# A change to a kernel

A Trainium2 kernel in Tile. Each change is traced through the code before it is run; then its result is given, and at the end why.

## The inputs

From the reference program:

~~~python
D_MODEL = 1024
BATCH = 1
SEQ = 2048
DEPTH = 1
D_MIX = D_MODEL
D_CONV = D_MIX // 2
CONV_GROUPS = 8
CONV_WIDTH = 3
D_DELTA = D_MIX - D_CONV
DN_HEADS = 4
DN_HEAD_DIM = D_DELTA // DN_HEADS
DN_CONV_WIDTH = 4
DN_CHUNK = 64
N_GROUPS = 4
EXPERTS_PER_GROUP = 8
N_EXPERTS = N_GROUPS * EXPERTS_PER_GROUP
TOP_K = 2
D_EXPERT = D_MODEL // 4
MOE_BLOCK = 128
LN_EPS = 1e-5
RMS_EPS = 1e-6
DEEP_ALPHA = (2 * DEPTH) ** 0.25
DEEP_BETA = (8 * DEPTH) ** -0.25
IN_SPLITS = [D_CONV, D_CONV, D_CONV, 3 * D_DELTA, D_DELTA, DN_HEADS, DN_HEADS]
D_IN = sum(IN_SPLITS)
kernel_name = "hymba_conv_gdn_hiermoe_deepnorm_adaln"
_drawn_inputs = setup_inputs
def setup_inputs(seed: int = 0) -> dict:
    key = jax.random.key(seed)
    ks = jax.random.split(key, 24)
    f32 = jnp.float32
    nrm = lambda k, shape, s: jax.random.normal(k, shape, f32) * s
    dt = jnp.exp(jax.random.uniform(ks[10], (DEPTH, DN_HEADS), f32, math.log(1e-3), math.log(1e-1)))
    return {
        "x": nrm(ks[0], (BATCH, SEQ, D_MODEL), 1.0),
        "c": nrm(ks[1], (BATCH, D_MODEL), 1.0),
        "w_ada": nrm(ks[2], (DEPTH, D_MODEL, 6 * D_MODEL), D_MODEL ** -0.5),
        "b_ada": nrm(ks[3], (DEPTH, 6 * D_MODEL), 0.01),
        "w_in": nrm(ks[4], (DEPTH, D_MODEL, D_IN), D_MODEL ** -0.5),
        "conv_w": nrm(ks[5], (DEPTH, CONV_WIDTH, D_CONV), CONV_WIDTH ** -0.5),
        "conv_norm_w": 1.0 + nrm(ks[6], (DEPTH, D_CONV), 0.01),
        "dn_conv_w": nrm(ks[7], (DEPTH, DN_CONV_WIDTH, 3 * D_DELTA), DN_CONV_WIDTH ** -0.5),
        "dn_A_log": jnp.log(jax.random.uniform(ks[8], (DEPTH, DN_HEADS), f32, 1.0, 16.0)),
        "dn_dt_bias": dt + jnp.log(-jnp.expm1(-dt)),
        "dn_norm_w": 1.0 + nrm(ks[9], (DEPTH, DN_HEAD_DIM), 0.01),
        "w_out": nrm(ks[11], (DEPTH, D_MIX, D_MODEL), D_MIX ** -0.5 * DEEP_BETA),
        "ln1_g": 1.0 + nrm(ks[12], (DEPTH, D_MODEL), 0.01),
        "ln1_b": nrm(ks[13], (DEPTH, D_MODEL), 0.01),
        "w_grp": nrm(ks[14], (DEPTH, D_MODEL, N_GROUPS), D_MODEL ** -0.5),
        "b_grp": nrm(ks[15], (DEPTH, N_GROUPS), 0.01),
        "w_exp": nrm(ks[16], (DEPTH, D_MODEL, N_EXPERTS), D_MODEL ** -0.5),
        "b_exp": nrm(ks[17], (DEPTH, N_EXPERTS), 0.01),
        "w_gate": nrm(ks[18], (DEPTH, N_EXPERTS, D_MODEL, D_EXPERT), D_MODEL ** -0.5),
        "w_up": nrm(ks[19], (DEPTH, N_EXPERTS, D_MODEL, D_EXPERT), D_MODEL ** -0.5),
        "w_down": nrm(ks[20], (DEPTH, N_EXPERTS, D_EXPERT, D_MODEL), D_EXPERT ** -0.5 * DEEP_BETA),
        "ln2_g": 1.0 + nrm(ks[21], (DEPTH, D_MODEL), 0.01),
        "ln2_b": nrm(ks[22], (DEPTH, D_MODEL), 0.01),
    }
def setup_inputs(seed=0):
    import zlib
    import numpy as np
    out = dict(_drawn_inputs(seed))
    spreads = {}
    factors = {'b_ada': 3.171,
     'conv_norm_w': 8.0,
     'dn_norm_w': 8.0,
     'ln1_g': 3.837,
     'ln1_b': 3.66,
     'b_grp': 33.462,
     'b_exp': 8.0,
     'ln2_g': 30.684,
     'ln2_b': 31.103}
    for name, (base, spread) in spreads.items():
        noise = np.random.default_rng([zlib.crc32(name.encode()), seed]).standard_normal(out[name].shape)
        drawn = base * np.exp(spread * noise) if base else spread * noise
        out[name] = __import__('jax').numpy.asarray(drawn.astype(out[name].dtype))
    for name, factor in factors.items():
        out[name] = (out[name] * factor).astype(out[name].dtype)
    return out
~~~

## The kernel

This version passes the check below. Parts that the changes do not touch are left out, as marked.

~~~python
from contextlib import ExitStack
import numpy as np
import concourse.bacc as bacc
import concourse.bass as bass
import concourse.tile as tile
from concourse import mybir
from concourse.bass_utils import run_bass_kernel_spmd
F32 = mybir.dt.float32
F32R = mybir.dt.float32r
I32 = mybir.dt.int32
U32 = mybir.dt.uint32
BF = mybir.dt.bfloat16
AF = mybir.ActivationFunctionType
OP = mybir.AluOpType
PSUM = bass.MemoryType.PSUM
DRAM = bass.MemoryType.DRAM
P = 128
D = 1024
SEQ = 2048
KD = D // P
# ... lines 21 to 39 left out
def dram(ap, offset, dims):
    return bass.AP(tensor=ap.tensor, offset=ap.offset + offset, ap=[list(d) for d in dims])
class Layer:
    def __init__(self, tc, ctx, I, out):
        self.tc, self.nc, self.I, self.out = tc, tc.nc, I, out
        self.ctx = ctx
        p = self.pool
        self.const = p(name="const", bufs=1)
# ... lines 48 to 64 stand in the diff
        self.mixc = p(name="mixc", bufs=1)
        self.small = p(name="small", bufs=4)
    def t16(self, shape, dt=F32, name="b16"):
        return self.big.tile(shape, dt, tag="b16", name=name)
    def t4(self, shape=(P, 1024), dt=F32, name="w4"):
        return self.wp.tile(list(shape), dt, tag="w4", name=name)
    def raw4(self, shape, name="raw"):
        return self.rawp.tile(list(shape), F32, tag="raw", name=name)
    def t2(self, shape=(P, 512), dt=F32, name="m2"):
        return self.mid.tile(list(shape), dt, tag="m2", name=name)
    def p2(self, shape=(P, 512), dt=F32, name="p2"):
        return self.pm.tile(list(shape), dt, tag="p2", name=name)
    def acc(self, name="acc"):
        return self.pacc.tile([P, 512], F32, tag="acc", name=name)
    def gps(self, name="gps"):
        return self.pgd.tile([P, 512], F32, tag="gps", name=name)
    def rsqrt(self, out, x, shape, tag="rs"):
        i = self.small.tile(list(shape), I32, tag=tag + "i", name="rsi")
        t = self.small.tile(list(shape), F32, tag=tag + "t", name="rst")
        for _ in self.newton(out, x, i, t):
            pass
    def newton(self, out, x, i, t):
# ... lines 87 to 91 left out
        for _ in range(3):
# ... lines 93 to 98 left out
    def consts(self):
        nc, c = self.nc, self.const
        mk = lambda n, s=(P, P), dt=F32: self.mixc.tile(list(s), dt, name=n)
        self.ident = c.tile([P, P], F32, name="ident")
        self.U = mk("U")
        self.ones = c.tile([P, P], F32, name="ones")
        bon = self.t2((P, P), name="bon")
# ... lines 106 to 109 left out
        nc.vector.memset(self.ones, 1.0)
        one = self.ones
        def sel(out, in_, pattern, op, base, cm):
            g.affine_select(out, in_, pattern=pattern, compare_op=op, fill=0.0, base=base, channel_multiplier=cm)
        sel(self.ident, one, [[1, P]], OP.is_equal, 0, -1)
        sel(self.U, one, [[1, P]], OP.is_ge, 0, -1)
        lst = self.t2((P, P), name="lst")
# ... lines 117 to 131 left out
    def columns(self, rows):
        nc = self.nc
        n = sum(k for _, _, k in rows)
        t = self.t2((P, P), name="rows_in")
        o = 0
        for ap, off, k in rows:
            self.load(t[o:o + k], dram(ap, off, [[P, k], [1, P]]))
            o += k
        ps = self.prt.tile([P, 512], F32, tag="rt", name="cols")
        nc.tensor.transpose(ps[:, 0:n], t[0:n], self.ident[0:n, 0:n])
        return ps
    def load_small(self):
        nc, I, c = self.nc, self.I, self.const
        ps = self.columns([(I["c"], 0, KD), (I["b_ada"], 0, 16)])
# ... lines 146 to 149 left out
    def load_small2(self):
        nc, I, c = self.nc, self.I, self.const
# ... lines 152 to 155 left out
        ps = self.columns([(I["dn_conv_w"], 0, 48), (I["conv_w"], 0, 12), (I["conv_norm_w"], 0, 4), (I["dn_norm_w"], 0, 1)])
# ... lines 157 to 161 left out
        self.ba_raw = self.mixc.tile([P, KD, 8], F32, name="ba_raw")
        self.load(self.ba_raw, dram(I["w_in"], 3584, [[3592, P], [P * 3592, KD], [1, 8]]))
        self.alog = c.tile([P, H], F32, name="alog")
        self.load(self.alog, dram(I["dn_A_log"], 0, [[0, P], [1, H]]))
        self.dtb = c.tile([P, H], F32, name="dtb")
        self.load(self.dtb, dram(I["dn_dt_bias"], 0, [[0, P], [1, H]]))
    def ada_load(self, p):
        w = {}
        for k in range(0, KD, 2):
            for sec in range(2):
                t = w[sec, k] = self.t2((P, 2, 256), name="ada_w")
                self.load(t, dram(self.I["w_ada"], k * P * 6144 + sec * D + p * 256, [[6144, P], [P * 6144, 2], [1, 256]]))
        return w
    def ada_part(self, p, w):
        nc, v = self.nc, self.nc.vector
        acc = self.xp.tile([P, 2, 256], F32, tag="x", name="ada_acc")
        for k in range(KD):
            sc = self.cact[:, k:k + 1]
            for sec in range(2):
                x = w[sec, k - k % 2][:, k % 2]
                if k == 0:
                    v.tensor_scalar(acc[:, sec], x, sc, None, op0=OP.mult)
                else:
                    v.scalar_tensor_tensor(acc[:, sec], x, sc, acc[:, sec], op0=OP.mult, op1=OP.add)
        ps = self.prt.tile([P, 512], F32, tag="rt", name="mod_ps")
        for j in range(4):
            nc.tensor.matmul(ps[:, j:j + 1], acc[:, j // 2, j % 2 * P:(j % 2 + 1) * P], self.ones[:, 0:1], start=True, stop=True)
# ... lines 189 to 192 left out
    def begin(self):
        nc = self.nc
        self.mod1 = self.const.tile([P, 16], F32, name="mod1")
        self.x0 = [self.t16([P, 4, D], name="x0") for _ in range(2)]
# ... lines 197 to 200 left out
        for p in range(4):
            for q in self.qs:
                if p == 0:
                    self.wq.append(self.load_w(self.wlist[q], keep=self.load))
                c = slice(p * 256, p * 256 + 256)
                self.load(self.x0[q][:, :, c], dram(self.I["x"], 4 * q * P * D + p * 256, [[D, P], [P * D, 4], [1, 256]]))
            if p == 2:
                self.load_small2()
            after = self.ada_load(p + 1) if p < 3 else None
            if p == 0:
                self.wq.append(self.load_w(self.wlist[2], keep=self.load))
                for w in self.wq:
                    for q in self.qs:
                        if len(self.begun) < BEGIN:
                            self.begun[id(w), q] = self.acc() if len(self.begun) < 3 else self.gps("acc2")
# ... lines 216 to 218 left out
            ada = after
# ... lines 220 to 226 left out
        for x in h:
            for _ in x:
                pass
        self.wq.append(self.load_w(self.wlist[3], keep=self.load))
    def product(self, ps, w, q, k):
        for n, (a, b) in enumerate(((w[0], self.hhi), (w[0], self.hlo), (w[1], self.hhi))):
            self.nc.tensor.matmul(ps, a[:, k, :], b[q][:, k, :], start=k + n == 0, stop=k == KD - 1 and n == 2)
    def ada_rest(self):
        nc, I = self.nc, self.I
        for sec in range(4):
            for n in range(2):
                c0 = 2048 + sec * D + n * 512
                acc = self.adp.tile([P, 512], F32, tag="acc", bufs=1, name="ada2_acc")
                for k in range(KD):
                    w = self.adp.tile([P, 512], F32, tag="w", name="ada2_w")
                    ld = nc.sync.dma_start(w, I["w_ada"][0, k * P:(k + 1) * P, c0:c0 + 512])
                    self.tc.keep_in_program_order(ld)
                    sc = self.cact[:, k:k + 1]
                    if k == 0:
                        nc.vector.tensor_scalar(acc, w, sc, None, op0=OP.mult)
                    else:
                        nc.vector.scalar_tensor_tensor(acc, w, sc, acc, op0=OP.mult, op1=OP.add)
                    yield
                yield
                b = self.adp.tile([1, 512], F32, tag="w", name="ada2_b")
                nc.sync.dma_start(b, dram(I["b_ada"], c0, [[1, 1], [1, 512]]))
                ps = self.gps("ada2_ps")
                nc.tensor.matmul(ps[0:1, :], self.ones[:, 0:1], acc, start=True, stop=True)
                nc.vector.tensor_tensor(b, ps[0:1, :], b, op=OP.add)
                nc.sync.dma_start(dram(self.d_mod, sec * D + n * 512, [[1, 1], [1, 512]]), b)
                yield
    def make_h(self, q):
# ... lines 259 to 263 left out
        for p in range(4):
            if first:
                x = self.x0[q][:, :, p * 256:p * 256 + 256]
            else:
                x = self.xp.tile([P, 4, 256], F32, tag="x", name="x_in")
                nc.sync.dma_start(x, dram(self.I["x"], 4 * q * P * D + p * 256, [[D, P], [P * D, 4], [1, 256]]))
            pt = []
            for d in range(2):
                ps = self.gps("xT") if first else self.acc("xT")
                for i in range(4):
                    nc.tensor.transpose(ps[:, i * P:(i + 1) * P], x[:, i, d * P:(d + 1) * P], self.ident)
                pt.append(ps)
            if first:
                yield
            for i, ps in enumerate(pt):
                d = 2 * p + i
                h = self.p2(name="hst")
# ... lines 281 to 288 left out
    def load_w(self, c0, n=P, keep=None):
        nc = self.nc
        raw = self.raw4((P, KD, n))
        (nc.sync.dma_start if keep is None else keep)(raw, dram(self.I["w_in"], c0, [[3592, P], [P * 3592, KD], [1, n]]))
        hi = self.t4((P, KD, n), F32R, name="w_hi")
        nc.scalar.activation(hi, raw, AF.Copy)
        lo = self.t4((P, KD, n), F32R, name="w_lo")
        (nc.vector if keep is None else nc.gpsimd).tensor_tensor(lo, raw, hi.bitcast(F32), op=OP.subtract)
        return hi, lo
    def next_w(self, c0):
        w = self.wq.pop(0) if self.wq else self.load_w(c0)
        assert self.wlist.pop(0) == c0
        if self.wlist and not self.wq:
            self.wq.append(self.load_w(self.wlist[0]))
        return w
    def proj(self, w, q):
        ps = self.begun.pop((id(w), q), None)
        if ps is None:
            ps = self.acc()
# ... lines 308 to 315 left out
    def beta_weights(self):
        nc, c = self.nc, self.const
        raw = self.ba_raw
# ... lines 319 to 323 left out
    def beta_gate(self, half):
# ... lines 325 to 327 left out
        st = self.ba_st
# ... lines 329 to 375 left out
    def qkv_tile(self, j):
        nc = self.nc
        w = self.next_w(1536 + j * P)
        for q in self.qs:
            ps = yield from self.proj(w, q)
            st = self.stg.tile([P, 516], F32, tag="st", name="st4")
# ... lines 382 to 404 left out
    def conv_group(self, j):
# ... lines 406 to 409 left out
        for q in self.qs:
# ... lines 411 to 414 left out
            st = self.stg.tile([P, 516], F32, tag="st", name="st3")
# ... lines 416 to 459 left out
    def gdn_a(self, ci):
# ... lines 461 to 465 left out
        for h in range(H):
            nc.tensor.transpose(pk[:, h * P:(h + 1) * P], kT[:, h], self.ident)
        for h in range(H):
            nc.tensor.transpose(pq[:, h * P:(h + 1) * P], qT[:, h], self.ident)
        ke = self.t2((P, H, P), name="ke")
# ... lines 471 to 489 left out
        for h in range(H):
            nc.tensor.transpose(pv[:, h * P:(h + 1) * P], vT[:, h], self.ident)
# ... lines 492 to 496 left out
        for i, gg in enumerate((self.ghi.bitcast(F32), self.glo)):
            gu = self.t2((P, H, P), F32R, name="gu")
            nc.gpsimd.tensor_tensor(gu, self.U[:, None, :].to_broadcast([P, H, P]),
                                    gg[:, ci, :, None].to_broadcast([P, H, P]), op=OP.mult)
            nc.tensor.matmul(pd, self.Lst, gu.rearrange("p h c -> p (h c)"), start=i == 0, stop=i == 1)
        gam = self.t2((P, H, P), name="gam")
# ... lines 503 to 517 left out
    def heads_of(self, src, ci):
        grp, c8 = divmod(ci, 8)
        return dram(src[grp], c8 * H * P * P, [[P, P], [P * P, H], [1, P]])
    def zero_blocks(self):
        nc = self.nc
        z = self.t2(name="zeros")
        nc.gpsimd.memset(z, 0.0)
        for t in self.d_T:
            self.tc.keep_in_program_order(
                nc.sync.dma_start(dram(t, 0, [[4096, P], [512, 8], [1, 512]]), z[:, None, :].to_broadcast([P, 8, 512])))
    def gdn_inv(self, grp):
        nc = self.nc
        Nd = self.invp.tile([P, 32, 32], F32, tag="inv", name="Nd")
        blocks = lambda t, d: dram(t[grp], d * 32 * (P + 1), [[P * P, 32], [P, 32], [1, 32]])
        for d in range(4):
            nc.sync.dma_start(Nd[32 * d:32 * d + 32], blocks(self.d_N, d))
        T = self.invp.tile([P, 32, 32], F32, tag="inv", name="Tinv")
# ... lines 535 to 537 left out
        tmp = self.t2((P, 256), name="tmpinv")
        for i in range(31, 0, -1):
            n = 32 - i
            a = Nd[:, 0:i, i:i + 1].to_broadcast([P, i, n])
            b = T[:, i:i + 1, i:32].to_broadcast([P, i, n])
# ... lines 543 to 548 left out
        for _ in range(3):
            yield
        blk = lambda t, d: t[32 * d:32 * d + 32]
        for sd, fields in enumerate((((Nd, 2), (T, 3), (Nd, 0), (T, 2)), ((Nd, 0), (T, 1), (Nd, 1), (T, 3)))):
            for f, (t, d) in enumerate(fields):
                nc.gpsimd.dma_start(dram(self.d_op[grp], sd * 32 * 4096 + f * 32, [[128, 32], [4096, 32], [1, 32]]), blk(t, d))
# ... lines 555 to 558 left out
        self.bdn, self.bdz = (self.invp.tile([P, 2, 4, P], F32, tag="inv", name=n) for n in ("bdn", "bdz"))
        for t in (self.bdn, self.bdz):
            nc.gpsimd.memset(t, 0.0)
    def gdn_merge(self, c0):
# ... lines 563 to 567 left out
        at = lambda t, gg, row, col, n: dram(t, (g0 + gg) * P * P + row * P + col, [[P, n], [2 * P * P, 4], [1, n]])
        n1, n2 = self.bdn[:, 0], self.bdn[:, 1]
        z1, z2 = self.bdz[:, 0], self.bdz[:, 1]
        op = self.t2((P, 4, 4, 32), name="inv_op")
        for o, gg, pr in quarter:
            nc.sync.dma_start(op[o:o + 32], dram(self.d_op[grp], (1 - pr) * 32 * 4096 + (g0 + gg) * 128, [[4096, 32], [256, 4], [1, 128]]))
# ... lines 574 to 579 left out
        xt = self.t2((P, 2, 4, 64), name="inv_xt")
# ... lines 581 to 592 left out
        t = self.t2((P, 2, 4, 32), name="inv_t")
# ... lines 594 to 619 left out
    def gdn_b(self, ci):
# ... lines 621 to 623 left out
        def ld(src, name):
            t = self.t2((P, H, P), name=name)
            nc.sync.dma_start(t, src[ci])
            return t
        T = self.t2((P, H, P), name="Tm")
# ... lines 629 to 678 left out
        sz = self.t2((P, H, P), name="szb")
        q, off = divmod(ci, 4)
        nc.sync.dma_start(sz, dram(self.szT[q], off * P, [[QW, P], [P * QW, H], [1, P]]))
        yield
        pT = self.gps("oT")
        for h in range(H):
            nc.tensor.transpose(pT[:, h * P:(h + 1) * P], o[:, h], self.ident)
        nc.vector.scalar_tensor_tensor(fl(sz), pT, self.dnw, fl(sz), op0=OP.mult, op1=OP.mult)
        nc.sync.dma_start(dram(self.yT[q], 4 * P * QW + off * P, [[QW, P], [P * QW, H], [1, P]]), sz)
        yield
    def scratch(self):
# ... lines 690 to 695 left out
        self.d_mod = mk("d_mod", (4, D))
# ... lines 697 to 702 left out
    def row(self, t, ap, off):
        return self.nc.sync.dma_start(t, dram(ap, off, [[0, P], [1, D]]))
    def mix_setup(self):
        nc, I = self.nc, self.I
        g, v = nc.gpsimd, nc.vector
        rows = self.t16([P, 4, D], name="rows")
        lg, lb, s2, h2 = (rows[:, i] for i in range(4))
# ... lines 710 to 715 stand in the diff
            v.scalar_tensor_tensor(s2, s2, 1.0, lg, op0=OP.add, op1=OP.mult)
            g.tensor_tensor(h2, h2, t, op=OP.add)
            self.nc.scalar.activation(lg, lg, AF.Copy, scale=ALPHA)
            self.nc.scalar.activation(lb, lb, AF.Copy, scale=ALPHA)
        return fold
    def load_wout(self):
        nc, I = self.nc, self.I
        g1 = self.xp.tile([P, D], F32, tag="x", name="gate1")
        self.row(g1, self.d_mod, 0)
        self.wo = []
        for n in range(2):
# ... lines 727 to 729 left out
            for k in range(0, KD, 2):
                r = self.raw4((P, 2, 512), name="wo_raw")
                nc.sync.dma_start(r, dram(I["w_out"], k * P * D + n * 512, [[D, P], [P * D, 2], [1, 512]]))
                nc.gpsimd.tensor_tensor(r, r, g1[:, None, c].to_broadcast([P, 2, 512]), op=OP.mult)
# ... lines 734 to 736 left out
            self.wo.append((hi, lo))
            while not self.second:
                yield
    def router_consts(self):
        nc, I, c = self.nc, self.I, self.mixc
        self.wr = c.tile([P, KD, 40], F32, name="wr")
        self.br = c.tile([P, 40], F32, name="br")
        nc.vector.memset(self.wr[:, :, 4:8], 0.0)
        nc.vector.memset(self.br[:, 4:8], -3.0e38)
        for a, n, w, b in ((0, 4, "w_grp", "b_grp"), (8, 32, "w_exp", "b_exp")):
            self.tc.keep_in_program_order(nc.sync.dma_start(self.wr[:, :, a:a + n], dram(I[w], 0, [[n, P], [n * P, KD], [1, n]])))
            self.tc.keep_in_program_order(nc.sync.dma_start(self.br[:, a:a + n], dram(I[b], 0, [[0, P], [1, n]])))
# ... lines 749 to 755 left out
        nc.gpsimd.affine_select(self.Us, self.ones, pattern=[[1, P]], compare_op=OP.is_gt, fill=0.0, base=0, channel_multiplier=-1)
# ... lines 757 to 759 left out
        b = self.t2((1, 2, 16), I32, name="bits_i")
# ... lines 761 to 764 left out
        self.entries = []
        e = self.t2((P, 512), I32, name="none")
        nc.gpsimd.memset(e, NONE)
        nc.sync.dma_start(dram(self.d_list, 0, [[2048, P], [512, 4], [1, 512]]), e[:, None, :].to_broadcast([P, 4, 512]))
    def mix_load(self, t):
        nc = self.nc
        q, off = divmod(t, 4)
        raw = self.raw4((P, KD, P), name="y_raw")
        nc.sync.dma_start(raw, dram(self.yT[q], off * P, [[QW, P], [P * QW, KD], [1, P]]))
        x = self.xp.tile([P, D], F32, tag="x", name="x_t")
        nc.sync.dma_start(x, self.I["x"][0, t * P:(t + 1) * P, :])
        hi = self.t4((P, KD, P), F32R, name="y_hi")
        nc.scalar.activation(hi, raw, AF.Copy)
        lo = self.t4((P, KD, P), F32R, name="y_lo")
        nc.vector.tensor_tensor(lo, raw, hi.bitcast(F32), op=OP.subtract)
        self.ready[t] = hi, lo, x
    def mix_tile(self, t):
# ... lines 782 to 786 left out
        slots = ((0, 7), (1, 3)) if t % 2 else ((1, 1), (1, 5)) if 0 < t < NT - 2 else ((0, 3), (0, 7), (1, 3))
        for n in range(2):
            ps = self.acc("mix")
# ... lines 790 to 795 left out
            self.mix_sum(t, n, ps, x)
# ... lines 797 to 802 left out
        self.finish_x(t, x)
        def logits():
            self.logits(t, h)
            self.finish(t, h)
        self.later.append(logits)
        if t % 2:
            self.later += [lambda: self.route(t - 1), lambda: self.rank(t - 1)]
        if t == 0:
            self.later.insert(0, self.router_bias)
    def mix_product(self, ps, hi, lo, n, k):
        for i, (a, b) in enumerate(((hi, 0), (hi, 1), (lo, 0))):
            self.nc.tensor.matmul(ps, a[:, k, :], self.wo[n][b][:, k, :], start=k + i == 0, stop=k == KD - 1 and i == 2)
    def stats(self, t):
        sm = lambda n, w=1: self.small.tile([P, w], F32, tag="n_" + n, bufs=2, name=n)
        self.st_ = sm("st", 2), sm("nm"), sm("ssq"), sm("ve"), sm("hv"), sm("t"), self.small.tile([P, 1], I32, tag="n_i", bufs=2, name="rsi")
    def mix_sum(self, t, n, ps, x):
        xs = x[:, n * 512:(n + 1) * 512]
        self.nc.vector.scalar_tensor_tensor(xs, xs, ALPHA, ps, op0=OP.mult, op1=OP.add, accum_out=self.st_[0][:, n:n + 1])
    def center(self, t, x, lo, h, parts=1):
        nc, v = self.nc, self.nc.vector
        st, nm, ssq = self.st_[:3]
        v.tensor_scalar(nm, st[:, 0:1], st[:, 1:2], -1.0 / D, op0=OP.add, op1=OP.mult)
# ... lines 825 to 828 left out
    def ln_root(self, t):
# ... lines 830 to 838 left out
        for _ in range(3):
            v.scalar_tensor_tensor(w, rs, hv, rs, op0=OP.mult, op1=OP.mult)
            v.scalar_tensor_tensor(rs, w, 1.5, rs, op0=OP.add, op1=OP.mult)
    def finish(self, t, h):
        self.nc.vector.scalar_tensor_tensor(h, h, self.roots[:, t:t + 1], self.B2, op0=OP.mult, op1=OP.add)
        self.nc.sync.dma_start(self.d_h2[t * P:(t + 1) * P, :], h)
    def finish_x(self, t, x):
        v = self.nc.vector
        v.scalar_tensor_tensor(x, x, self.means[t], self.Ga, op0=OP.add, op1=OP.mult)
        v.scalar_tensor_tensor(x, x, self.roots[:, t:t + 1], self.Ba, op0=OP.mult, op1=OP.add)
        self.nc.sync.dma_start(self.d_xa[t * P:(t + 1) * P, :], x)
    def last_tile(self):
        nc, v, t = self.nc, self.nc.vector, NT - 1
        hi, lo, x = self.ready.pop(t)
        x0, h0 = self.last
        assert not self.later
# ... lines 855 to 884 stand in the diff
        self.route(t, 1)
        self.rank_count(t, 1)
        self.rank_sums(1)
        self.rank_place(t, 1)
# ... lines 889 to 900 stand in the diff
        o = t % 2 * 40
        self.products_sum(self.pl[:, o:o + 40], self.products_turn(h))
    def products_turn(self, h):
        nc = self.nc
        hT = []
        for n in range(2):
            ps = self.acc("hT")
            for i in range(4):
                nc.tensor.transpose(ps[:, i * P:(i + 1) * P], h[:, (4 * n + i) * P:(4 * n + i + 1) * P], self.ident)
            s = self.p2(name="hTs")
            nc.scalar.activation(s, ps, AF.Copy)
            hT.append(s)
        return hT
    def products_sum(self, out, hT):
        for k in range(KD):
            self.nc.tensor.matmul(out, hT[k // 4][:, (k % 4) * P:(k % 4 + 1) * P], self.wr[:, k, :], start=k == 0, stop=k == KD - 1)
    def route(self, t, w=2):
        nc = self.nc
        v = nc.vector
        pl = self.pl
        X = mybir.AxisListType.X
        tl = lambda n, s, dt=F32: self.small.tile([P] + list(s), dt, tag="r_" + n, bufs=2 if n in ("ent", "pi", "ge", "d", "ew") else 1, name=n)
        sm = self.rs_ = lambda n, s, dt=F32: tl(n, (2,) + tuple(s[1:]), dt)[:, 0:w]
        lg = sm("lg", (2, 40))
        for j in range(w):
            v.scalar_tensor_tensor(lg[:, j], pl[:, 40 * j:40 * j + 40], self.roots[:, t + j:t + j + 1], self.br, op0=OP.mult, op1=OP.add)
# ... lines 927 to 938 left out
        v.tensor_tensor(oh, self.iota[:, None, 0:4].to_broadcast([P, w, 4]), gi[:, :, None].to_broadcast([P, w, 4]), op=OP.is_equal)
        t84 = sm("t84", (2, 8, 4))
        for j in range(w):
            v.tensor_tensor(t84[:, j], lg[:, j, 8:40].rearrange("p (g e) -> p e g", g=4), oh[:, j, None, :].to_broadcast([P, 8, 4]), op=OP.mult)
        el = sm("el", (2, 8))
        v.tensor_reduce(el, t84, axis=X, op=OP.add)
# ... lines 945 to 954 left out
        for j in range(w):
            nc.gpsimd.tensor_copy(ent[:, j, :, 0], self.tok[:, t + j, 0:1].to_broadcast([P, 2]))
# ... lines 957 to 963 left out
    def rank(self, t):
        self.rank_count(t)
        self.rank_sums()
        self.rank_place(t)
    def rank_count(self, t, w=2):
        v, sm = self.nc.vector, self.rs_
        ge = sm("ge", (2, 2))
        v.tensor_copy(ge, self.j8[:, :, 0:2])
        v.scalar_tensor_tensor(ge, ge, float(NG), self.gi[:, :, None].to_broadcast([P, w, 2]), op0=OP.mult, op1=OP.add)
        o = sm("o", (2, 2, 32))
        for j in range(w):
            v.tensor_tensor(o[:, j], self.iota[:, None, :].to_broadcast([P, 2, 32]), ge[:, j, :, None].to_broadcast([P, 2, 32]), op=OP.is_equal)
        ob = sm("ob", (2, 32), BF)
        v.tensor_tensor(ob, o[:, :, 0], o[:, :, 1], op=OP.add)
        self.picks = ge, o, ob
    def rank_sums(self, w=2):
        pr, ob, mm = self.pl[:, 128:224], self.picks[2], self.nc.tensor.matmul
        mm(pr[:, 0:32], self.Us, ob[:, 0], start=True, stop=True)
        if w == 2:
            mm(pr[:, 32:64], self.ob, ob[:, 0], start=True, stop=False)
            mm(pr[:, 32:64], self.Us, ob[:, 1], start=False, stop=True)
        mm(pr[:, 64:96], self.ob, ob[:, 0], start=True, stop=w == 1)
        if w == 2:
            mm(pr[:, 64:96], self.ob, ob[:, 1], start=False, stop=True)
    def rank_place(self, t, w=2):
        nc, v, sm, ent, pr = self.nc, self.nc.vector, self.rs_, self.ent, self.pl[:, 128:224]
        ge, o, ob = self.picks
        rk = sm("rk", (2, 32))
        v.tensor_tensor(rk, pr[:, 0:32 * w].rearrange("p (j c) -> p j c", j=w), self.base[:, None, :].to_broadcast([P, w, 32]), op=OP.add)
        v.tensor_tensor(self.base, self.base, pr[:, 64:96], op=OP.add)
        for j in range(w):
            v.tensor_tensor(o[:, j], o[:, j], rk[:, j, None, :].to_broadcast([P, 2, 32]), op=OP.mult)
        pos = sm("pos", (2, 2))
        v.tensor_reduce(pos, o, axis=mybir.AxisListType.X, op=OP.add)
        v.scalar_tensor_tensor(pos, ge, float(SEQ), pos, op0=OP.mult, op1=OP.add)
        pi = sm("pi", (2, 2), I32)
        self.chain.append(v.tensor_copy(pi, pos))
        for j in range(w):
            for k in range(2):
                i = nc.gpsimd.indirect_dma_start(out=self.d_list, out_offset=bass.IndirectOffsetOnAxis(ap=pi[:, j, k:k + 1], axis=0),
                                                 in_=ent[:, j, k, :], in_offset=None)
                self.apart(i, self.entries)
    def apart(self, i, others):
        for j in others:
            self.tc.declare_no_dep(i.ins, j.ins, reason="places of their own")
        others.append(i)
    def after(self, i, others):
        for j in others:
# ... lines 1012 to 1022 stand in the diff
        self.pk = p(name="pk", bufs=1, space=PSUM)
    def load_up(self, e):
# ... lines 1025 to 1031 stand in the diff
    def load_first(self):
        nc, I = self.nc, self.I
        self.w_up, self.w_dn, self.raw_up, self.raw_dn = {}, {}, {}, {}
        r = self.t16([P, KD, 512], name="gu_raw0")
        for i, w in enumerate(("w_gate", "w_up")):
            nc.sync.dma_start(r[:, :, i * DE:(i + 1) * DE], dram(I[w], 0, [[DE, P], [P * DE, KD], [1, DE]]))
        self.raw_up[0] = [r[:, k:k + 2] for k in range(0, KD, 2)]
        self.raw_up[1] = []
        for k in range(KD):
            r = self.t2((P, 1, 512), name="gu_raw1")
            for i, w in enumerate(("w_gate", "w_up")):
# ... lines 1043 to 1049 stand in the diff
        nc = self.nc
        hi = self.t16([P, KD, 512], F32R, name="gu_hi")
        lo = self.t16([P, KD, 512], F32R, name="gu_lo")
        self.w_up[e] = hi, lo
        raw = self.raw_up.pop(e)
        n = KD // len(raw)
        for k, r in enumerate(raw):
# ... lines 1057 to 1068 left out
    def gather(self, idx, hr):
        return self.nc.gpsimd.indirect_dma_start(out=hr, out_offset=None, in_=self.d_h2,
                                                 in_offset=bass.IndirectOffsetOnAxis(ap=idx[:, 0:1], axis=0),
                                                 bounds_check=SEQ - 1, oob_is_err=False)
    def blank(self, t):
        self.nc.scalar.activation(t, self.ones[:, None, :].to_broadcast([P, KD, P]), AF.Copy, scale=0.0)
    def turn(self, hr):
        for k in range(KD):
            self.nc.tensor.transpose(self.pTs[k // 4][:, k % 4], hr[:, k * P:(k + 1) * P], self.ident)
# ... lines 1078 to 1095 left out
    def hidden(self, ps, idx):
        nc = self.nc
        h = self.hp.tile([P, DE], F32, tag="hid", name="hid", bufs=2)
# ... lines 1099 to 1104 left out
    def hidden_turn(self, h):
        for k in range(2):
            self.nc.tensor.transpose(self.phs[:, k], h[:, k * P:(k + 1) * P], self.ident)
    def hidden_turned(self):
        nc, ps = self.nc, self.phs
# ... lines 1110 to 1112 left out
        nc.vector.tensor_tensor(lo, ps, hi.bitcast(F32), op=OP.subtract)
# ... lines 1114 to 1129 left out
    def scatter(self, y, idx, e=None):
        i = self.nc.gpsimd.indirect_dma_start(out=self.d_xa, out_offset=bass.IndirectOffsetOnAxis(ap=idx[:, 0:1], axis=0),
                                              in_=y, in_offset=None, bounds_check=SEQ - 1, oob_is_err=False, compute_op=OP.add)
        if e is not None:
# ... lines 1134 to 1136 left out
            self.scatters.append((e, i))
    def moe(self):
# ... lines 1139 to 1145 left out
        nc.vector.tensor_reduce(sets, two, axis=mybir.AxisListType.X, op=OP.add)
# ... lines 1147 to 1164 left out
        hr = [self.hrp.tile([P, D], F32, tag="hr", name="hr") for _ in range(2)]
        for t in hr + second:
            self.blank(t)
        idx = []
        for j in range(2):
            t = mc.tile([P, NE, 4], I32, name=f"idx{j}")
            idx.append(t)
# ... lines 1172 to 1181 stand in the diff
        pd = lambda e, j: [pds[(4 * e + 2 * j + n) % 3] for n in range(2)]
        def fetch(e, j):
            rows[e, j] = r = second[e % 2] if j else hr[e] if e < 2 else self.hrp.tile([P, D], F32, tag="hr", name="hr")
# ... lines 1185 to 1191 stand in the diff
            entries(j, 6, NE, self.entries + first)
        self.after(self.row(self.gate2, self.d_mod, 3 * D), first)
        self.load_up(3)
        def turned(e, j):
            xT[e, j] = self.turned(self.pTs)
        def act(e, j):
# ... lines 1198 to 1211 left out
        for e in range(NE):
# ... lines 1213 to 1216 left out
            if e + 2 < NE:
                self.load_down(e + 2)
            if e + 4 < NE:
                self.load_up(e + 4)
# ... lines 1221 to 1224 left out
            if e < last:
                gate_up(e, 0)
                for _ in range(3):
# ... lines 1228 to 1235 left out
                for _ in su:
                    pass
# ... lines 1238 to 1249 left out
            for _ in sd:
                pass
# ... lines 1252 to 1275 left out
    def overflow_plan(self):
        nc, mc = self.nc, self.mc
        v = nc.vector
        X = mybir.AxisListType.X
# ... lines 1280 to 1292 left out
        v.tensor_tensor(mt, self.base[:, :, None].to_broadcast([P, 32, 14]),
                        thr[:, None, :].to_broadcast([P, 32, 14]), op=OP.is_gt)
        yield
        v.tensor_reduce(ov, mt, axis=X, op=OP.add)
# ... lines 1297 to 1306 left out
        for n in range(2):
            c = slice(16 * n, 16 * n + 16)
            v.tensor_tensor(me, a[:, None, :].to_broadcast([P, 16, 32]), io[:, c, None].to_broadcast([P, 16, 32]), op=OP.is_le)
            yield
            v.tensor_reduce(eb[:, c], me, axis=X, op=OP.add)
            yield
            v.tensor_tensor(me, me, ov[:, None, :].to_broadcast([P, 16, 32]), op=OP.mult)
            yield
            v.tensor_reduce(pb[:, c], me, axis=X, op=OP.add)
# ... lines 1316 to 1330 left out
    def overflow(self):
        nc, tc, mc = self.nc, self.tc, self.mc
        most = mc.tile([1, 1], F32, name="most")
        nc.vector.tensor_reduce(most, self.base[0:1, :], axis=mybir.AxisListType.X, op=OP.max)
        some = mc.tile([1, 1], I32, name="some")
        nc.vector.tensor_scalar(some, most, 2.0 * P, None, op0=OP.is_gt)
        n = nc.values_load(some[0:1, 0:1], min_val=0, max_val=1)
        with tc.For_i(0, n, 1):
            for _ in self.overflow_plan():
                pass
            self.overflow_blocks()
    def overflow_blocks(self):
        nc, tc, I, g = self.nc, self.tc, self.I, self.nc.gpsimd
        n = nc.values_load(self.nov[0:1, 0:1], min_val=0, max_val=32)
        def rows(out, src, idx):
            g.indirect_dma_start(out=out, out_offset=None, in_=src, in_offset=bass.IndirectOffsetOnAxis(ap=idx, axis=0))
        with tc.For_i(0, n, 1):
            it = self.hp.tile([P, 2, KD], I32, tag="ovi", name="ovi", bufs=1)
            g.tensor_tensor(it[:, 0], self.koff, self.plan[:, 1, 0:1].to_broadcast([P, KD]), op=OP.add)
# ... lines 1350 to 1357 stand in the diff
            for k in range(2):
                rows(raw[2][:, k], dram(I["w_down"], 0, [[D, NE * DE], [1, D]]), it[:, 1, k:k + 1])
            self.raw_up["ov"], self.raw_dn["ov"] = [r[:, k:k + 2] for r in raw[:2] for k in (0, 2)], raw[2]
            for parts in (self.split_up("ov"), self.split_down("ov")):
                for _ in parts:
                    pass
            hr = self.yp.tile([P, D], F32, tag="y", name="ov_hr")
            self.blank(hr)
            self.gather(ent, hr)
            self.gate_up(self.turned(self.turn(hr)), self.w_up["ov"], self.pgs[0])
            hT = self.hidden_T(self.hidden(self.pgs[0], ent))
            self.down(hT, self.w_dn["ov"], self.pds[0:2])
            self.scatter(self.put(self.pds[0:2]), ent)
            t = self.hp.tile([P, 3, 32], I32, tag="ovs", name="ovs", bufs=1)
# ... lines 1372 to 1378 stand in the diff
    def tail(self):
        nc = self.nc
        g, b = self.g2b2
        v, act = nc.vector, nc.scalar
        junk, stats = (self.hrp.tile([P, D], F32, tag="hr", name=n) for n in ("junk", "stats"))
# ... lines 1384 to 1387 left out
        for i in range(NT // 4):
            x = self.t16([P, 4, D], name="tail_x")
            for j in range(4):
                t = 4 * i + j
                nc.sync.dma_start(x[:, j], self.d_xa[t * P:(t + 1) * P])
                xs.append(x[:, j])
        t, cols = 0, self.pgs[0]
        for n, nv in TAIL:
            f = stats[:, 64 * len(groups):64 * len(groups) + 64]
            c = cols[:, 16 * len(groups):16 * len(groups) + 16]
            groups.append((t, n, nv, f[:, 0:24].rearrange("p (i c k) -> p i c k", i=2, c=2),
# ... lines 1399 to 1401 left out
        def sums(p):
            for t, n, nv, st, mv, sm, sq, nm, nb, rs, ve, hv, w in groups[p:p + 1]:
                for i in range(nv, n):
                    act.activation(junk, xs[t + i], AF.Identity, accum_out=sm[:, i:i + 1])
        def squares(p):
            for t, n, nv, st, mv, sm, sq, nm, nb, rs, ve, hv, w in groups[p:p + 1]:
# ... lines 1408 to 1411 left out
        def moments(p):
            for t, n, nv, st, mv, sm, sq, nm, nb, rs, ve, hv, w in groups[p:p + 1]:
                for i in range(nv):
                    for c in range(2):
                        v.bn_stats(st[:, i, c], xs[t + i][:, c * 512:c * 512 + 512])
                        yield
                    v.bn_aggr(mv[:, i], st[:, i])
                v.tensor_scalar(nm[:, 0:nv], mv[:, 0:nv, 0], -1.0, None, op0=OP.mult)
                v.tensor_scalar(ve[:, 0:nv], mv[:, 0:nv, 1], LN_EPS, None, op0=OP.add)
        def scales(p):
            for t, n, nv, st, mv, sm, sq, nm, nb, rs, ve, hv, w in groups[p:p + 1]:
# ... lines 1423 to 1441 left out
        def normal(p):
            t, n, nv, st, mv, sm, sq, nm, nb, rs, ve, hv, w_ = groups[p]
            for i in range(n):
                act.activation(xs[t + i][:, TS:], xs[t + i][:, TS:], AF.Identity, scale=rs[:, i:i + 1], bias=nb[:, i:i + 1])
        def affine(p):
            t, n, nv, st, mv, sm, sq, nm, nb, rs, ve, hv, w_ = groups[p]
            for i in range(t, t + n):
# ... lines 1449 to 1453 left out
                nc.sync.dma_start(dram(self.out, i * P * D, [[D, P], [1, D]]), x)
        def run(*works):
            for w in works:
                for _ in w:
                    pass
# ... lines 1459 to 1464 left out
        for p in range(len(groups)):
# ... lines 1466 to 1470 left out
            for big, k in ((moments(p + 2), 2), (affine(p), 1 if p + 2 < len(groups) else 2)):
                for _ in big:
                    for _ in range(k):
                        next(small, None)
            run(small)
    def main(self):
        self.begin()
        for half in range(2):
# ... lines 1479 to 1493 left out
            self.sides.append([self.gdn(half), RA if half == 0 else RB])
            for j in range(4):
                if half == 0 and j == 1:
                    self.sides.append([self.ada_rest(), ADA])
                yield from self.z_tile(j)
            for j in range(4):
                if j == 2 and half == 0:
                    self.sides.append([self.make_h(2), MH2])
                n = 0
                for _ in self.conv_group(j):
                    n += 1
                    if half == 0 and (j, n) == (3, 13):
                        self.sides.append([self.make_h(3), MH3])
                    if half == 1 and (j, n) == (3, 1):
                        self.sides.append([self.load_wout(), WO])
# ... lines 1509 to 1518 left out
        for t in range(NT):
            while self.gdn_done <= min(t + 1, NT - 1):
                self.step(self.sides[0])
            if t == NT - 4:
                self.load_first()
            if t < NT - 1:
# ... lines 1525 to 1530 stand in the diff
    def gdn(self, half):
        c0 = 8 * half
        for c in range(8):
            yield from self.gdn_a(c0 + c)
        yield from self.gdn_inv(half)
# ... lines 1536 to 1546 left out
    def drive(self):
        self.sides, self.later, self.gdn_done = [], [], 0
        for _ in self.main():
            for x in list(self.sides):
                x.append(x.pop() if len(x) > 2 else 0.0)
                x[2] += x[1]
                while x[2] >= 1 and x in self.sides:
                    x[2] -= 1
                    self.step(x)
        while self.sides:
            self.step(self.sides[0])
# ... lines 1558 to 1563 stand in the diff
            self.load_small()
            self.gdn_consts()
            self.hhi, self.hlo, self.wq, cols = {}, {}, [], []
            for j in range(4):
                cols += [1536 + (4 + j) * P, 1536 + j * P, 1536 + (8 + j) * P]
            cols += [3072 + j * P for j in range(4)]
            for j in range(4):
# ... lines 1571 to 1577 stand in the diff
                self.moe()
            with self.tc.manual_schedule(engines={mybir.EngineType.SP}):
                self.tail()
def build(tc, I, out):
    with ExitStack() as ctx:
        Layer(tc, ctx, I, out).run()
def kernel(**inputs):
    nc = bacc.Bacc("TRN2", target_bir_lowering=False, num_devices=1)
    arrays, I = {}, {}
    for name, a in inputs.items():
        a = np.ascontiguousarray(a)
        arrays[f"in_{name}_dram"] = a
        I[name] = nc.dram_tensor(f"in_{name}_dram", a.shape, mybir.dt.from_np(a.dtype), kind="ExternalInput").ap()
    out = nc.dram_tensor("out_0_dram", (1, SEQ, D), F32, kind="ExternalOutput").ap()
    with tile.TileContext(nc) as tc:
        build(tc, I, out)
    r = run_bass_kernel_spmd(nc, [arrays], core_ids=[0])
    return r.results[0]["out_0_dram"]
~~~

## The check

Each version is built for the chip and then run in the instruction-level simulator with its race detector on. The run must end, and the outputs must be finite and agree with the reference within bounds. A version can fail by a data race, a semaphore race, a deadlock, NaN or inf, wrong values, a read of memory that it has not written, or a refusal by the build. The simulator fills memory that was never written with NaN and refuses most reads of bytes that still belong to an earlier tile. Tile gives a tile its slot at its first write; tiles of one tag take their slots in the order in which the code first writes them, while other ready work may be reordered; a deadlock over slots is found when the kernel is built.

## Change 1, to the kernel above

~~~diff
--- before.py
+++ after.py
@@ -48,17 +48,19 @@
         self.dr = p(name="dr", bufs=1, space=DRAM)
         self.big = p(name="big", bufs=6)
     def pool(self, stack=None, **k):
-        return (stack or self.ctx).enter_context(self.tc.tile_pool(**k))
+        return (stack or self.ctx).enter_context(self.tc.tile_pool(reuse_waits="tile", **k))
     def mixer_pools(self, st):
         p = lambda **k: self.pool(st, **k)
         self.pacc = p(name="pacc", bufs=3, space=PSUM)
         self.pgd = p(name="pgd", bufs=4, space=PSUM)
         self.prt = p(name="prt", bufs=1, space=PSUM)
-        self.adp = p(name="adp", bufs=2)
-        self.stg = p(name="stg", bufs=2)
-        self.invp = p(name="invp", bufs=2)
+        self.early = ExitStack()
+        q = lambda **k: self.pool(self.early, side="right", **k)
+        self.adp = q(name="adp", bufs=2)
+        self.stg = q(name="stg", bufs=2)
+        self.invp = q(name="invp", bufs=2)
+        self.rawp = q(name="rawp", bufs=2)
         self.wp = p(name="wp", bufs=6)
-        self.rawp = p(name="rawp", bufs=2)
         self.xp = p(name="xp", bufs=2)
         self.mid = p(name="mid", bufs=11)
         self.pm = p(name="pm", bufs=6)
@@ -710,6 +712,9 @@
         for t, ap, off in ((lg, I["ln1_g"], 0), (lb, I["ln1_b"], 0), (s2, self.d_mod, 2 * D), (h2, self.d_mod, D)):
             self.row(t, ap, off)
         self.Ga, self.Ba, self.G2, self.B2 = lg, lb, s2, h2
+        self.b2_rows = self.mixc.tile([P, P], F32, name="b2_rows")
+        for i, (ap, off) in enumerate(((self.d_mod, D), (self.d_mod, 2 * D), (I["ln1_b"], 0))):
+            nc.sync.dma_start(self.b2_rows[KD * i:KD * i + KD], dram(ap, off, [[P, KD], [1, P]]))
         def fold():
             t = self.raw4((P, D), name="rowt")
             v.scalar_tensor_tensor(t, s2, 1.0, lb, op0=OP.add, op1=OP.mult)
@@ -855,30 +860,35 @@
         self.stats(t)
         ps = [self.acc("mix")]
         mix = lambda n, a, b: [self.mix_product(ps[n], hi, lo, n, k) for k in range(a, b)]
-        mix(0, 0, 1)
+        self.load_down(0)
+        self.load_up(2)
+        mix(0, 0, 4)
         turned = self.products_turn(h0)
-        mix(0, 1, 6)
+        mix(0, 4, KD)
         self.pl = self.prt.tile([P, 512], F32, tag="rt", name="lg")
         self.products_sum(self.pl[:, 0:40], turned)
-        mix(0, 6, KD)
-        self.finish(t - 1, h0)
-        self.route(t - 1, 1)
-        self.rank_count(t - 1, 1)
-        self.mix_sum(t, 0, ps[0], x)
-        ps.append(self.acc("mix"))
-        mix(1, 0, 6)
-        self.rank_sums(1)
-        mix(1, 6, KD)
         whi, wlo = self.t16([P, KD, 512], F32R, name="gu_hi"), self.t16([P, KD, 512], F32R, name="gu_lo")
         self.w_up[0] = whi, wlo
         raw = self.raw_up.pop(0)
-        for k in range(0, KD, 2):
+        def high(k):
             nc.scalar.activation(whi[:, k:k + 2], raw[k // 2], AF.Copy)
-        self.rank_place(t - 1, 1)
+        self.finish(t - 1, h0)
+        self.mix_sum(t, 0, ps[0], x)
+        self.finish_x(t - 1, x0)
+        high(0)
+        high(2)
+        self.route(t - 1, 1)
+        self.rank_count(t - 1, 1)
+        high(4)
+        high(6)
+        ps.append(self.acc("mix"))
+        mix(1, 0, KD)
+        self.rank_sums(1)
         self.mix_sum(t, 1, ps[1], x)
         h = self.t4(name="h2")
         self.center(t, x, lo, h, 2)
         turned = self.products_turn(h)
+        self.rank_place(t - 1, 1)
         self.ln_root(t)
         self.pl = self.prt.tile([P, 512], F32, tag="rt", name="lg")
         self.products_sum(self.pl[:, 0:40], turned)
@@ -889,12 +899,20 @@
         self.finish(t, h)
         for k in range(0, KD, 2):
             v.tensor_tensor(wlo[:, k:k + 2], raw[k // 2], whi[:, k:k + 2].bitcast(F32), op=OP.subtract)
-        self.finish_x(t - 1, x0)
         self.finish_x(t, x)
     def router_bias(self):
+        nc, v = self.nc, self.nc.vector
         pl = self.prt.tile([P, 512], F32, tag="rt", name="lgb")
-        self.products_sum(pl[:, 0:40], self.products_turn(self.B2))
-        self.nc.vector.tensor_tensor(self.br, self.br, pl[:, 0:40], op=OP.add)
+        nc.tensor.transpose(pl[:, 0:24], self.b2_rows[0:24], self.ident[0:24, 0:24])
+        c = self.mixc.tile([P, 64], F32, name="b2_cols")
+        v.tensor_copy(c[:, 0:24], pl[:, 0:24])
+        b2, prod = c[:, 0:KD], self.p2((P, 40, KD), name="b2_prod")
+        v.scalar_tensor_tensor(c[:, 8:16], c[:, 8:16], 1.0, c[:, 16:24], op0=OP.add, op1=OP.mult)
+        v.tensor_tensor(b2, b2, c[:, 8:16], op=OP.add)
+        v.tensor_tensor(prod, self.wr.rearrange("p k c -> p c k"), b2[:, None, :].to_broadcast([P, 40, KD]), op=OP.mult)
+        v.tensor_reduce(c[:, 24:64], prod, axis=mybir.AxisListType.X, op=OP.add)
+        nc.tensor.matmul(pl[:, 64:104], self.ones, c[:, 24:64], start=True, stop=True)
+        v.tensor_tensor(self.br, self.br, pl[:, 64:104], op=OP.add)
     def logits(self, t, h):
         if t % 2 == 0:
             self.pl = self.prt.tile([P, 512], F32, tag="rt", name="lg")
@@ -1012,11 +1030,11 @@
             self.tc.add_manual_dep(i.ins, j.ins.name, mybir.DependencyInfo(mybir.DependencyClass.Sync, mybir.DependencyReason.DATA))
     def moe_pools(self, st):
         p = lambda **k: self.pool(st, **k)
-        self.hrp = p(name="hrp", bufs=2)
-        self.rawp = p(name="raw8", bufs=6)
+        self.raws.append(p(name="raw8b", bufs=3))
         self.yp = p(name="yp", bufs=3)
         self.xtp = p(name="xtp", bufs=2)
         self.hp = p(name="hp", bufs=3)
+        self.hrp = p(name="hrp", bufs=2)
         self.mc = p(name="mc", bufs=1)
         self.small = p(name="small2", bufs=2)
         self.ph = p(name="ph", bufs=1, space=PSUM)
@@ -1025,7 +1043,7 @@
         nc, I = self.nc, self.I
         self.raw_up[e] = raw = []
         for k in range(0, KD, 4):
-            r = self.rawp.tile([P, 4, 512], F32, tag="raw", name="gu_raw")
+            r = self.raws[e % 2].tile([P, 4, 512], F32, tag="raw", name="gu_raw")
             for i, w in enumerate(("w_gate", "w_up")):
                 nc.sync.dma_start(r[:, :, i * DE:(i + 1) * DE], dram(I[w], (expert(e) * D + k * P) * DE, [[DE, P], [P * DE, 4], [1, DE]]))
             raw += [r[:, 0:2], r[:, 2:4]]
@@ -1043,7 +1061,7 @@
                 nc.sync.dma_start(r[:, 0, i * DE:(i + 1) * DE], dram(I[w], (expert(1) * D + k * P) * DE, [[DE, P], [1, DE]]))
             self.raw_up[1].append(r)
     def load_down(self, e):
-        r = self.rawp.tile([P, 2, D], F32, tag="raw", name="dn_raw")
+        r = self.raws[e % 2].tile([P, 2, D], F32, tag="raw", name="dn_raw")
         self.raw_dn[e] = r
         return self.nc.sync.dma_start(r, dram(self.I["w_down"], expert(e) * DE * D, [[D, P], [P * D, 2], [1, D]]))
     def split_up(self, e):
@@ -1172,10 +1190,9 @@
         def entries(j, a, b, deps):
             i = nc.sync.dma_start(idx[j][:, a:b], dram(self.d_list, a * SEQ * 4 + j * P * 4, [[4, P], [SEQ * 4, b - a], [1, 4]]))
             self.after(i, deps)
-        self.load_down(0)
-        for j in range(2):
-            entries(j, 0, 6, self.entries)
-        self.load_up(2)
+        entries(0, 0, 2, self.entries)
+        entries(0, 2, 6, self.entries)
+        entries(1, 0, 6, self.entries)
         self.load_down(1)
         at = lambda e, j: idx[j][:, e, :]
         rows, xT, hid, hT, y = {}, {}, {}, {}, {}
@@ -1185,7 +1202,7 @@
             return self.gather(at(e, j), r)
         first = [fetch(e, 0) for e in range(2)]
         for i in self.split_up(1):
-            self.after(i, self.entries[-1:])
+            pass
         for e in range(2):
             when(e, POOL, lambda: fetch(e, 1))
         for j in range(2):
@@ -1350,8 +1367,8 @@
             g.tensor_tensor(it[:, 1], self.koff, self.plan[:, 2, 0:1].to_broadcast([P, KD]), op=OP.add)
             ent = self.hp.tile([P, 4], I32, tag="ove", name="ove", bufs=1)
             rows(ent, self.d_list, self.plan[:, 0, 0:1])
-            raw = [self.rawp.tile([P, 4, 512], F32, tag="raw", name="ov_gu") for _ in range(2)]
-            raw.append(self.rawp.tile([P, 2, D], F32, tag="raw", name="ov_dn"))
+            raw = [self.raws[1].tile([P, 4, 512], F32, tag="raw", name="ov_gu") for _ in range(2)]
+            raw.append(self.raws[1].tile([P, 2, D], F32, tag="raw", name="ov_dn"))
             for k in range(KD):
                 for i, src in enumerate(("w_gate", "w_up")):
                     rows(raw[k // 4][:, k % 4, i * DE:(i + 1) * DE], dram(I[src], 0, [[DE, NE * D], [1, DE]]), it[:, 0, k:k + 1])
@@ -1372,7 +1389,7 @@
             g.tensor_copy(t, self.plan)
             g.tensor_copy(self.plan[:, :, 0:31], t[:, :, 1:32])
     def tail_rows(self):
-        gb = self.rawp.tile([P, 2, D], F32, tag="raw", name="ln2")
+        gb = self.raws[0].tile([P, 2, D], F32, tag="raw", name="ln2")
         self.g2b2 = gb[:, 0], gb[:, 1]
         for t, n in zip(self.g2b2, ("ln2_g", "ln2_b")):
             self.row(t, self.I[n], 0)
@@ -1525,6 +1542,8 @@
                 yield from self.mix_tile(t)
         while self.sides:
             self.step(self.sides[0])
+        self.early.close()
+        self.raws = [self.pool(self.late, name="raw8a", bufs=3, side="right")]
         E = mybir.EngineType
         with self.tc.manual_schedule(engines={E.PE, E.Activation, E.DVE, E.SP}):
             self.last_tile()
@@ -1558,6 +1577,7 @@
     def run(self):
         self.second, self.ready = False, {}
         self.scratch()
+        self.late = ExitStack()
         with ExitStack() as st:
             self.mixer_pools(st)
             self.consts()
@@ -1571,7 +1591,7 @@
                 cols += [512 + j * P, 1024 + j * P, j * P]
             self.wlist = cols * 2
             self.drive()
-        with ExitStack() as st:
+        with self.late as st:
             self.moe_pools(st)
             E = mybir.EngineType
             with self.tc.manual_schedule(engines={E.PE, E.Activation, E.DVE, E.Pool, E.SP}):
~~~

### Trace

1. Hunks in order.
 - `pool` passes `reuse_waits="tile"` to every pool.
 - `adp`, `stg`, `invp`, `rawp` move to an `early` stack on the right side.
 - `mix_setup` adds `b2_rows` [128,128] in `mixc`, with three loads of 8 rows each.
 - `last_tile` issues `load_down(0)` and `load_up(2)` first, reorders both mixes, moves `high(k)` and `finish_x(t - 1, x0)` earlier and `rank_place(t - 1, 1)` later.
 - `router_bias` is recomputed from 24 rows in `prt`, one `p2` tile and a new `b2_cols`.
 - `moe_pools` adds `raw8b` (3 slots) and puts `hrp` after `hp`; `load_up`/`load_down` pick `raws[e % 2]`.
 - `entries` is split 0:2, 2:6; the `split_up(1)` dependency goes.
 - Overflow uses `raws[1]`, `tail_rows` uses `raws[0]`.
 - `main` closes `early` and opens `raw8a` on `late`; `run` makes `late` and enters it for the MoE.

2. Are the pool names live at use? `self.late = ExitStack()` precedes `drive`; `self.raws = [...]` precedes `last_tile()`, where `load_down(0)` and `load_up(2)` index `raws[0]` only. `raw_dn` and `raw_up` come from `load_first` at `t == NT - 4`. `raws[1]` is appended in `moe_pools`, before `load_down(1)` and `load_up(3)`. On exit `late` unwinds the MoE pools and then `raw8a`, which is alone on the right. The mixer stack pops left pools only. The order holds.

3. Does anything use an early pool after `self.early.close()`? `last_tile` takes `acc`, `p2`, `t4`, `t16`, `prt`, `small` and `raws[0]` tiles. `raw4` stands in `load_w`, `load_wout`, `mix_load` and `fold`; `gdn_merge` uses `bdn`, `bdz`. The loop `while self.sides: self.step(self.sides[0])` has finished, and `assert not self.later` says the deferred work is gone. The last `y_raw` is read in `mix_load`, earlier in the code. The first three `raw8a` tiles, on the bytes of the early pools, can wait only on readers already traced, so SP cannot wait on its own later work for them.

4. Slots of the two raw pools. `raw8a`: down 0 takes one, up 2 two (k = 0, 4), three in all. At e = 0, `load_down(2)` reuses down 0's slot and `load_up(4)` those of up 2. `raw8b`: down 1, up 3 twice; at e = 1 down 3 and up 5 follow in the same slots. The old six slots, first written down 0, up 2, down 1, up 3, rotated to exactly the same predecessors. At the end (e = 29) the last odd down, 31, follows down 29. Overflow takes 2 + 1 = 3 tiles of `raws[1]`, which has three; the `ln2` rows sit in `raws[0]` and are not displaced. No new wait appears.

5. Space. `raw8a` is 3 × 8 KiB = 24 KiB. It takes the room of `adp` (2 + 2×2 KiB), `stg` (2×2080 B), `invp` (2×4 KiB) and `rawp` (2×4 KiB): 6144 + 4160 + 8192 + 8192 = 26688 B against 24576. `raw8a` and `raw8b` together equal the old six slots. `mixc` grows by 512 + 256 B. The full total cannot be formed from the printed lines.

6. Could `gu_raw1`, held in `mid` and read by `split_up(1)` after the mixer pools close, deadlock with a MoE tile written sooner on ACT? The left side is now `wp` 24 KiB, `xp` 8, `mid` 22, `pm` 12, then `mixc`. `raw8b` covers 0–24 KiB, which is `wp`; `yp` 24–36 reaches only the first 4 KiB of `mid`; `xtp` follows and is written by `turned`, after `split_up(1)`. `hrp`, blanked before `split_up(1)`, now stands behind `yp`, `xtp` and `hp`. `xtp` and `hp` have unseen tiles, so its offset is an estimate, but two hi/lo pairs of 4 KiB in `xtp` put `hrp` at 52 KiB plus `hp`, near or past the end of `mid` at 54. That looks like the reason for the move. The place of `second` is left out, so this remains a risk without a fault shown.

7. `last_tile` on PE. `acc` has three banks: `ps[0]`, then two `hT`. The fourth, `ps[1]`, needs a free slot, and both `hT` slots are free by then: `products_sum`, earlier on PE, needs ACT's copies of them; `mix_sum(t, 0, ps[0], x)` is traced before the `append` too. DVE runs `finish(t - 1)` and then `mix_sum 0`, which needs only `mix(0, 0..8)`, all ahead on PE. `products_turn(h)` takes `acc` banks whose readers, ACT's copies or DVE's `mix_sum`, come earlier. Each `mix` group keeps its own bank, so a `start` of another group clears none of its bits.

8. `whi` is written by `high(0)` before `mix(1, 0, KD)`. Does it need a slot that only later work frees? The `b16` tag has six slots; which ones are occupied is partly unseen. If it waits on `wo[0]`, `mix(0, 4, KD)` is already issued. If it waited on `wo[1]`, PE's `mix(1)` needs only an `acc` slot whose readers are traced before ACT's `high`, so it does not need `high`. `rows` is still read by `finish_x(t, x)` at the end, after `whi` and `wlo`, exactly as in the passing order. No cycle on either reading.

9. `rank_place(t - 1, 1)` moved: its `self.pl[:, 128:224]` must be the first `lg`. The second `self.pl = self.prt.tile` is traced after it. `self.picks` still comes from `rank_count(t - 1, 1)`, `self.rs_` and `self.ent` from `route(t - 1, 1)`; `route(t, 1)` is later. The second `products_sum` waits for the single `prt` slot, released by DVE's `rank_place`, which needs `rank_sums(1)`, earlier on PE. `self.base` is updated before `rank_place(t, 1)`. The order is preserved.

10. `finish_x(t - 1, x0)` reads `means[t-1]`, `roots[t-1]`, `Ga`, `Ba`, all set already; earlier is only safer for the two-buffer `nm`.

11. `router_bias` values. Row 8i+k holds 128 elements from k·128, so after the transpose column k at partition p is element 128k+p, matching `wr[p, k]`. Columns 0:8 are `d_mod` row 1, 8:16 row 2, 16:24 `ln1_b`. `(c+1)*ln1_b` plus row 1 equals `fold`'s `h2 + (s2+1)*lb`, with `lb` not yet scaled by `ALPHA`. `prod` is [128,40,8], 1280 B in a 2048 B slot; the reduction fills 24:64; `ones.T @ c` sums partitions onto all 128 rows. `br[:, 4:8]` gains 0, as `wr` is 0 there.

12. Operand rules there: the transpose reads 24 written partitions from 0 with a 24×24 identity. Each VectorE op has at most one PSUM input, and the Trainium skill's PSUM page allows one. The matmul to `pl[:, 64:104]` clears bits, not data, and columns 0:24 were already copied. The `d_mod` loads stand beside `self.row(t, ap, off)` loads of the same tensor, so they follow `ada_rest`'s stores through tracked accesses.

13. `entries(0, 0, 2)` and `(0, 2, 6)` each take `self.after(i, deps)` over all scatters; the gathers `fetch(e, 0)` of e = 0, 1 read columns inside the first. The dropped `after` on `split_up(1)` ordered a weight split behind a list scatter; they share no bytes, and the raw loads are ordered by the tile accesses.

14. Forecast: a pass. The riskiest new accesses are `load_down(0)` and `load_up(2)` on bytes of the closed early pools, closed by `while self.sides:` and `assert not self.later` together with tile release. What is left is the unseen behaviour of `reuse_waits` and the place of `second`; a failure there would most likely be a deadlock.

Verdict before the run: it passes the check (chance of passing: 80 in 100).

### Result

The version passed the check. It also gave the right result on a Trainium2 chip.

## Why change 1 passed

A near version deadlocked:

~~~text
DeadlockException: Deadlock detected!
Tile ov_gu_17821 (needed by I-17727, BassTileLoopBlock from kernel.py::1355) is waiting for a slot of tag 'raw' of pool 'raw8a' (bufs=3); only 1 of that tag's slots is held (by ln2_17520), but this control-flow block can't start until as many are free as its body uses.
If the tiles on a line above must be live at the same time, raise bufs= for their tag or give some of them another tag.
  line 1612, in kernel: with tile.TileContext(nc) as tc:
~~~

From that version to this one:

~~~diff
--- before.py
+++ after.py
@@ -713,5 +713,5 @@
             self.row(t, ap, off)
         self.Ga, self.Ba, self.G2, self.B2 = lg, lb, s2, h2
-        self.b2_rows = self.t2((P, P), name="b2_rows")
+        self.b2_rows = self.mixc.tile([P, P], F32, name="b2_rows")
         for i, (ap, off) in enumerate(((self.d_mod, D), (self.d_mod, 2 * D), (I["ln1_b"], 0))):
             nc.sync.dma_start(self.b2_rows[KD * i:KD * i + KD], dram(ap, off, [[P, KD], [1, P]]))
@@ -905,12 +905,12 @@
         pl = self.prt.tile([P, 512], F32, tag="rt", name="lgb")
         nc.tensor.transpose(pl[:, 0:24], self.b2_rows[0:24], self.ident[0:24, 0:24])
-        c = self.t2((P, 512), name="b2_cols")
+        c = self.mixc.tile([P, 64], F32, name="b2_cols")
         v.tensor_copy(c[:, 0:24], pl[:, 0:24])
-        b2, prod = c[:, 0:KD], c[:, 64:384].rearrange("p (c k) -> p c k", c=40)
+        b2, prod = c[:, 0:KD], self.p2((P, 40, KD), name="b2_prod")
         v.scalar_tensor_tensor(c[:, 8:16], c[:, 8:16], 1.0, c[:, 16:24], op0=OP.add, op1=OP.mult)
         v.tensor_tensor(b2, b2, c[:, 8:16], op=OP.add)
         v.tensor_tensor(prod, self.wr.rearrange("p k c -> p c k"), b2[:, None, :].to_broadcast([P, 40, KD]), op=OP.mult)
-        v.tensor_reduce(c[:, 384:424], prod, axis=mybir.AxisListType.X, op=OP.add)
-        nc.tensor.matmul(pl[:, 64:104], self.ones, c[:, 384:424], start=True, stop=True)
+        v.tensor_reduce(c[:, 24:64], prod, axis=mybir.AxisListType.X, op=OP.add)
+        nc.tensor.matmul(pl[:, 64:104], self.ones, c[:, 24:64], start=True, stop=True)
         v.tensor_tensor(self.br, self.br, pl[:, 64:104], op=OP.add)
     def logits(self, t, h):
@@ -1368,6 +1368,6 @@
             ent = self.hp.tile([P, 4], I32, tag="ove", name="ove", bufs=1)
             rows(ent, self.d_list, self.plan[:, 0, 0:1])
-            raw = [self.raws[0].tile([P, 4, 512], F32, tag="raw", name="ov_gu") for _ in range(2)]
-            raw.append(self.raws[0].tile([P, 2, D], F32, tag="raw", name="ov_dn"))
+            raw = [self.raws[1].tile([P, 4, 512], F32, tag="raw", name="ov_gu") for _ in range(2)]
+            raw.append(self.raws[1].tile([P, 2, D], F32, tag="raw", name="ov_dn"))
             for k in range(KD):
                 for i, src in enumerate(("w_gate", "w_up")):
~~~

The place that the near version broke is the overflow body, which takes two `ov_gu` tiles and one `ov_dn` tile of tag `raw` at once. Each half pool has `bufs=3`, so all three slots must be free when the loop block starts. `tail_rows` takes one `ln2` tile from `self.raws[0]`, and `tail` reads it through `g, b = self.g2b2` after `moe()`, for rows of `d_xa` into which the overflow loop scatters, so that slot stays held across the overflow loop.

In this version the loop takes `self.raws[1].tile(...)`, where the expert loads of odd number are the only other users, and its three tiles meet three slots.

The near version drew them from `self.raws[0]`. There `ln2_17520` held one of three, two were left, and the body needs three. The message says exactly that: the block `can't start until as many are free as its body uses`. The holder's last readers, in `tail`, work on rows of `d_xa` into which the block scatters, so they wait for the block and the slot could never be freed before it. The deadlock is found at build time, whether or not any expert overflows in the data.

Before the split, one pool of six slots held the `ln2` tile and the three overflow tiles together, four of six. The deciding rule, that a control-flow block waits for all its slots at once, comes from the message; the counts come from the code.

The trace in hindsight. The forecast was right. Step 4 decided it: "Overflow takes 2 + 1 = 3 tiles of `raws[1]`, which has three", with the `ln2` rows in `raws[0]`. It did not state that a loop block needs all three free before it starts.

Step 4 also has a false claim, "exactly the same predecessors". With six slots in rotation, `load_down(31)` came six tiles after the first tile of `load_up(30)`, since e = 28 loads only down 30; now it follows down 29, as the step itself says. The step's "No new wait appears" falls with that claim: down 31 now waits for the readers of down 29, and the overflow block for all three slots of `raws[1]`, the one of down 31 among them.

Step 6 estimated the place of `hrp` and guessed the reason for its move; step 8 rested on left-out `b16` users; step 5 left the space total open. The pass settles that space suffices and that neither the `second` doubt of step 6 nor `reuse_waits` causes a deadlock here.

To carry over. When one tile pool is split into smaller ones, count for each loop block all the tiles its body takes from one tag, and add any tile of that tag that is held across the block for a later reader. Where such a tile, one that the body does not use, is held across the block, the sum must fit that tag's `bufs`.
